# A change to a kernel

A Trainium2 kernel in raw Bass. Each change is traced through the code before it is run; then its result is given, and at the end why.

## The inputs

From the reference program:

~~~python
D_MODEL = 1024
BATCH = 1
SEQ = 256
DEPTH = 2
DEC_BATCH = 8
DEC_SEQ = 16
PAST_LEN = 512
CHUNK = 64
N_A_LAYERS = DEPTH // 2
N_B_LAYERS = DEPTH - N_A_LAYERS
D_FF = 2816
SSM_GROUP = 16
N_GROUPS = D_MODEL // SSM_GROUP
SSM_STATE = 64
DT_MIN = 1e-3
DT_MAX = 1e-1
N_HEADS = 16
HEAD_DIM = D_MODEL // N_HEADS
N_LEFT_CHUNKS = 8
BAND_PAST = N_LEFT_CHUNKS * CHUNK
BAND = (N_LEFT_CHUNKS + 1) * CHUNK
MAX_REL = 128
N_REL = 2 * MAX_REL + 1
EPS = 1e-6
SCALE = HEAD_DIM ** -0.5
NEG_INF = -1e30
kernel_name = 'yoco_s5_chunkband_relbias_encoder_step'
_drawn_inputs = setup_inputs
def setup_inputs(seed: int = 0) -> dict:
    key = jax.random.key(seed)
    ks = jax.random.split(key, 24)
    f32 = jnp.float32
    D = D_MODEL
    def nrm(k, shape, scale):
        return scale * jax.random.normal(k, shape, f32)
    cache_rows = min(BAND_PAST, PAST_LEN)
    ssm_state_shape = (N_A_LAYERS, DEC_BATCH, N_GROUPS, SSM_STATE)
    return {
        'x_prompt': nrm(ks[0], (BATCH, SEQ, D), 1.0),
        'x_sample': nrm(ks[1], (DEC_BATCH, DEC_SEQ, D), 1.0),
        'state_ssm_re': nrm(ks[2], ssm_state_shape, 0.1),
        'state_ssm_im': nrm(ks[3], ssm_state_shape, 0.1),
        'cache_k': nrm(ks[4], (DEC_BATCH, cache_rows, N_HEADS, HEAD_DIM), 1.0),
        'cache_v': nrm(ks[5], (DEC_BATCH, cache_rows, N_HEADS, HEAD_DIM), 1.0),
        'norm_gains': 1.0 + nrm(ks[6], (DEPTH, 6, D), 0.05),
        'ffn1_w_in': nrm(ks[7], (DEPTH, D, 2 * D_FF), D ** -0.5),
        'ffn1_w_out': nrm(ks[8], (DEPTH, D_FF, D), D_FF ** -0.5),
        'ffn2_w_in': nrm(ks[9], (DEPTH, D, 2 * D_FF), D ** -0.5),
        'ffn2_w_out': nrm(ks[10], (DEPTH, D_FF, D), D_FF ** -0.5),
        'ssm_lambda_re': -0.5 * jnp.exp(nrm(ks[11], (N_A_LAYERS, N_GROUPS, SSM_STATE), 0.01)),
        'ssm_lambda_im': math.pi * jnp.broadcast_to(jnp.arange(SSM_STATE, dtype=f32), (N_A_LAYERS, N_GROUPS, SSM_STATE)),
        'ssm_log_step': jax.random.uniform(ks[12], (N_A_LAYERS, N_GROUPS), f32, math.log(DT_MIN), math.log(DT_MAX)),
        'ssm_b_re': nrm(ks[13], (N_A_LAYERS, N_GROUPS, SSM_STATE, SSM_GROUP), (2 * SSM_GROUP) ** -0.5),
        'ssm_b_im': nrm(ks[14], (N_A_LAYERS, N_GROUPS, SSM_STATE, SSM_GROUP), (2 * SSM_GROUP) ** -0.5),
        'ssm_c_re': nrm(ks[15], (N_A_LAYERS, N_GROUPS, SSM_GROUP, SSM_STATE), SSM_STATE ** -0.5),
        'ssm_c_im': nrm(ks[16], (N_A_LAYERS, N_GROUPS, SSM_GROUP, SSM_STATE), SSM_STATE ** -0.5),
        'ssm_d': nrm(ks[17], (N_A_LAYERS, D), 1.0),
        'ssm_w_glu': nrm(ks[18], (N_A_LAYERS, D, 2 * D), D ** -0.5),
        'kv_norm': 1.0 + nrm(ks[19], (D,), 0.05),
        'w_kv': nrm(ks[20], (D, 2 * D), D ** -0.5),
        'attn_w_q': nrm(ks[21], (N_B_LAYERS, D, D), D ** -0.5),
        'attn_w_o': nrm(ks[22], (N_B_LAYERS, D, D), D ** -0.5),
        'attn_rel_bias': nrm(ks[23], (N_B_LAYERS, N_HEADS, N_REL), 0.2),
    }
def setup_inputs(seed=0):
    import zlib
    import numpy as np
    out = dict(_drawn_inputs(seed))
    spreads = {}
    factors = {}
    for name, (base, spread) in spreads.items():
        noise = np.random.default_rng([zlib.crc32(name.encode()), seed]).standard_normal(out[name].shape)
        drawn = base * np.exp(spread * noise) if base else spread * noise
        out[name] = __import__('jax').numpy.asarray(drawn.astype(out[name].dtype))
    for name, factor in factors.items():
        out[name] = (out[name] * factor).astype(out[name].dtype)
    return out
~~~

## The kernel

This version passes the check below. Parts that the changes do not touch are left out, as marked.

~~~python
import math
import numpy as np
import concourse.bass as bass
from concourse import mybir
F32 = mybir.dt.float32
F32R = mybir.dt.float32r
ALU = mybir.AluOpType
ACT = mybir.ActivationFunctionType
AX_X = mybir.AxisListType.X
P = 128
D = 1024
DT = D // P
SEQ = 256
NB = 8
LS = 16
TOK = SEQ + NB * LS
# ... lines 17 to 21 left out
NS = 64
# ... lines 23 to 29 left out
NH = 16
HD = 64
KC = 512
KB = KC // P
KN = KC + LS
NREL = 257
PAD = 128
EPS = 1e-6
SCALE = HD ** -0.5
NEG = -1e30
# ... lines 40 to 42 left out
STAGES = [("in", 22), ("out", 8), ("glu", 8), ("in", 22), ("out", 8), ("kv", 8),
          ("in", 22), ("out", 8), ("q", 4), ("o", 4), ("in", 22), ("out", 8)]
STARTS = [sum(c for _, c in STAGES[:i]) for i in range(len(STAGES) + 1)]
# ... lines 46 to 51 left out
def inputs_of(nc, shapes):
    return {n: nc.dram_tensor(f"in_{n}_dram", s, F32, kind="ExternalInput").ap() for n, s in shapes.items()}
class Link:
    def __init__(self, eng, sem):
        self.eng, self.sem, self.n = eng, sem, 0
    def mark(self, ins):
        self.n += 1
        ins.then_inc(self.sem, 1)
        return self.n
    def settle(self, n=None):
        self.eng.wait_ge(self.sem, self.n if n is None else n)
# ... lines 63 to 65 left out
def build(nc, A, O, scratch):
    base = 16512
    place = {"at": base}
    def sb(name, shape, dt=F32, at=None):
        size = 4 * int(np.prod(shape[1:]))
        if at is None:
            at = place["at"]
            place["at"] += (size + 31) // 32 * 32
        return nc.alloc_sbuf_tensor_at(name, shape, dt, offset=at)
# ... lines 75 to 79 left out
    ident = sb("ident", [P, P])
# ... lines 81 to 83 left out
    consts = sb("consts", [P, 3])
# ... lines 85 to 91 left out
    ffn_temps = place["at"]
# ... lines 93 to 97 left out
    R = place["at"]
# ... lines 99 to 103 left out
    def region(plan, skip=0):
        at = R + 4 * skip
        out = []
        for name, shape, dt in plan:
            out.append(sb(name, shape, dt, at=at))
            at += (4 * int(np.prod(shape[1:])) + 31) // 32 * 32
        assert at <= 229344, (at, name)
        return out
    gain_rows, prow, lstep, table_rev = region([
        ("gain_rows", [112, P], F32), ("prow", [NPAIR, NTAB + 12, P], F32), ("lstep", [NPAIR, 4], F32),
        ("table_rev", [NH, PAD + NREL], F32)], skip=2 * DT * TOK)
    (ssm_t, ssm_m, ssm_ca, ssm_f, ssm_tmp, ssm_e0, ssm_u, b_nat, c_nat, c_z, c_masked, ca_tmp, st_rows, st_in,
     ) = region([
# ... lines 117 to 122 left out
         ("ssm_u", [P, DT, TOK], F32),
# ... lines 124 to 128 left out
         ("st_rows", [P, 2, 2, P], F32),
         ("st_in", [P, 2, NB, NPAIR], F32)])
    st_out = sb("st_out", [P, 2, NB, NPAIR], at=ffn_temps)
    st_prompt = sb("st_prompt", [P, 2, NPAIR], at=ffn_temps + 4 * 2 * NB * NPAIR)
    ssm_g = y
    gv = y[:].rearrange("p a b -> p (a b)").rearrange("p (r j s q) -> p r j s q", r=2, j=HP, s=NC16)
# ... lines 135 to 152 stand in the diff
    def acc(s, h):
        return psum[:, s + 2 * h, 0:TOK]
    names = """const_landed io_landed const_made gain_rows_t tables_t gains_ready
        w_hi_ready w_lo_ready chunk_done acc_read
        x_transposed x_new x_hi_ready x_lo_ready squared sq_added total_ready std_ready rstd_ready
# ... lines 158 to 169 stand in the diff
        kind = STAGES[stage][0]
        if kind == "in":
            w = {0: A["ffn1_w_in"][0], 3: A["ffn2_w_in"][0], 6: A["ffn1_w_in"][1], 10: A["ffn2_w_in"][1]}[stage]
        elif kind == "out":
            w = {1: A["ffn1_w_out"][0], 4: A["ffn2_w_out"][0], 7: A["ffn1_w_out"][1], 11: A["ffn2_w_out"][1]}[stage]
        else:
            w = {"glu": A["ssm_w_glu"], "q": A["attn_w_q"], "o": A["attn_w_o"]}[kind][0] if kind != "kv" else A["w_kv"]
        if kind in ("in", "glu"):
            v = w.rearrange("(k p) (h n) -> h p k n", p=P, h=2)
            return [v[h][:, :, bass.ts(i, P)] for h in range(2)]
        v = w.rearrange("(k p) n -> p k n", p=P)
        if kind == "out":
            return [v[:, h * (FT // 2):(h + 1) * (FT // 2), bass.ts(i, P)] for h in range(2)]
        return [v[:, h * (DT // 2):(h + 1) * (DT // 2), bass.ts(i, 2 * P)] for h in range(2)]
# ... lines 184 to 205 left out
    with nc.Block() as block:
        @block.sync
        def _(sp):
            def load(dst, src, sem):
                sp.dma_start(dst, src).then_inc(sem, 16)
# ... lines 211 to 223 left out
            def weights(stage, first=0, last=None):
                kind, count = STAGES[stage]
                last = count if last is None else last
                def one(i, s, n, wait):
                    if wait:
                        sp.wait_ge(S["w_lo_ready"], n - 1)
                    for dst, src in zip(weight_slot(w_raw[s], kind), weight_source(stage, i)):
                        sp.dma_start(dst, src).then_inc(w_landed[s], 16)
                n0 = STARTS[stage]
                if n0 + first < 2:
                    for i in range(2):
                        one(i, i, n0 + i, False)
                    first = 2
                if first < last:
                    with sp.Fori(first // 2, last // 2) as turn:
                        i = turn * 2
                        for s in range(2):
                            one(i + s, s, i + (n0 + s), True)
            weights(0, 0, 2)
            sp.wait_ge(S["trp_made"], 1)
            sp.dma_start(scratch["bias"], table_rev[:]).then_inc(S["trp_stored"], 16)
            sp.wait_ge(S["trp_stored"], 16)
            skew = bass.AP(tensor=scratch["bias"].tensor, offset=PAD, ap=[[PAD + NREL, NH], [-1, P], [1, SEQ]])
            sp.dma_start(scratch["tiles"], skew).then_inc(S["trp_stored"], 16)
# ... lines 248 to 250 left out
            sp.wait_ge(S["chunk_done"], STARTS[2])
# ... lines 252 to 255 left out
            for ri, n in enumerate(("state_ssm_re", "state_ssm_im")):
                load(st_rows[:, ri], A[n][0].rearrange("(t b) (j g) s -> (b j) t (g s)", t=2, g=2), S["ssm_landed"])
            sp.wait_ge(S["sout_ready"], 1)
            for ri, n in enumerate(("ssm_re_s", "ssm_im_s")):
                sp.dma_start(O[n][0].rearrange("(t b) (j g) s -> (b j) t (g s)", t=2, g=2), st_rows[:, ri]).then_inc(S["stored"], 16)
            for ri, n in enumerate(("ssm_re_p", "ssm_im_p")):
                sp.dma_start(O[n][0, 0].rearrange("(j g) s -> j (g s)", g=2), c_masked[0:NPAIR, ri]).then_inc(S["stored"], 16)
            weights(2, 4)
            weights(3)
            weights(4)
            weights(5)
            weights(6, 0, 4)
            sp.wait_ge(S["kv_copied_v"], DT * TT // 4)
            sp.wait_ge(S["kv_copied_a"], DT * TT // 4)
            kvo = [kv_tok[:, :, w * D:(w + 1) * D] for w in range(2)]
            for w, (np_, ns_) in enumerate((("k_p", "k_s"), ("v_p", "v_s"))):
                sp.dma_start(O[np_][0].rearrange("(t p) h d -> p t (h d)", p=P), kvo[w][:, 0:2]).then_inc(S["stored"], 16)
                sp.dma_start(O[ns_].rearrange("b l h d -> (b l) (h d)"), kvo[w][:, 2]).then_inc(S["stored"], 16)
            sp.dma_start(scratch["v"].rearrange("(t p) d -> p t d", p=P), kvo[1]).then_inc(S["stored"], 16)
            sp.dma_start(scratch["kT"].rearrange("p (m t) -> p m t", m=DT), kvT[:, 0:DT, :]).then_inc(S["stored"], 16)
# ... lines 276 to 317 stand in the diff
            ov = x_out[:]
            sp.wait_ge(S["out_copied_v"], TT)
            sp.wait_ge(S["out_copied_a"], TT)
            sp.dma_start(O["y_prompt"][0].rearrange("(t p) d -> p t d", p=P), ov[:, 0:2]).then_inc(S["stored"], 16)
            sp.dma_start(O["y_sample"].rearrange("b l d -> (b l) d"), ov[:, 2]).then_inc(S["stored"], 16)
            sp.wait_ge(S["stored"], 16 * 12)
        @block.scalar
        def _(act):
            link = Link(act, S["act_link"])
            def split_hi(s, n, kind, wait_used):
                act.wait_ge(w_landed[s], ((n - s) * 16) + 32)
                if wait_used:
                    act.wait_ge(S["chunk_done"], n - 1)
                z = slot_size(kind)
                act.activation(w_hi[s][:, 0:z], w_raw[s][:, 0:z], ACT.Copy).then_inc(S["w_hi_ready"], 1)
            def prepare_next(stage, i, s):
                kind, count = STAGES[stage]
                split_hi(s, i + (STARTS[stage] + 2), kind, True)
# ... lines 336 to 352 left out
            def root(j):
# ... lines 354 to 356 left out
                act.activation(std[:], psum[:, TOT, 0:TOK], ACT.Sqrt, bias=consts[:, 0:1], scale=1.0 / D).then_inc(S["std_ready"], 1)
            def split_x(name, col, xn0, norm):
                for m in range(DT):
                    act.wait_ge(S["x_new"], xn0 + m + 1)
                    act.activation(x_hi[:, m, :], x[:, m, :], ACT.Copy, scale=gain(col + m)).then_inc(S["x_hi_ready"], 1)
# ... lines 362 to 368 left out
            def out_step(norm):
                def f(m, s, n):
                    act.wait_ge(S["acc_read"], n + 1)
                    square(y[:, bass.ds(m, 1), :] if not isinstance(m, int) else y[:, m:m + 1, :], m + norm * DT, s)
                return f
            def glu_step(norm):
                def f(m, s, n):
                    act.wait_ge(S["chunk_done"], n + 1)
# ... lines 377 to 379 left out
            def o_step(norm):
                def f(i, s, n):
                    act.wait_ge(S["acc_read"], n + 1)
# ... lines 383 to 397 left out
            act.activation(row[COS], row[ANG], ACT.Sin, bias=consts[0:NPAIR, 1:2], scale=-1.0).then_inc(S["rows_made"], 1)
# ... lines 399 to 410 left out
            for m in range(DT):
                act.wait_ge(S["u_scaled"], m + 1)
                act.activation(ssm_u[:, m, :], scaled[:, m % 2, :], ACT.Copy, scale=gain(gain_col(0, 2, m))).then_inc(S["u_ready"], 1)
            act.wait_ge(S["st_tr"], 1)
            act.activation(st_in[:].rearrange("p r b j -> p (r b j)"), psum[:, 7, :], ACT.Copy).then_inc(S["st_copied"], 1)
            for half in range(2):
                for ri in range(2):
# ... lines 418 to 421 left out
                    act.activation(c_z[:, ri, :], psum[:, 5 + ri, :], ACT.Copy, scale=(1.0, -1.0)[ri]).then_inc(S["cz_ready"], 1)
                for s in range(QL):
                    for ri in range(2):
# ... lines 425 to 427 left out
                        act.activation(ssm_t[:, s, ri, :], psum[:, 5 + ri, :], ACT.Copy).then_inc(S["z_copied"], 1)
                for t2 in range(HT // 2):
                    act.wait_ge(S["f_mm"], half * 2 + t2 + 1)
                    fv = ssm_f[:].rearrange("p r (t j) n -> p t r j n", j=4)
                    for j in range(4):
                        for ri in range(2):
                            src = psum[:, j, 0:4 * NQ].rearrange("p (t r n) -> p r t n", t=2, r=2)[:, ri]
                            act.activation(fv[:, 2 * t2:2 * t2 + 2, ri, j, :], src, ACT.Copy).then_inc(S["f_copied"], 1)
                for t in range(HT):
                    m = half * HT + t
                    act.wait_ge(S["y_mm"], m + 1)
                    act.activation(ssm_u[:, m, :].rearrange("p (n r) -> p n r", r=QL),
                                   psum[:, 5 + t % 2, 0:TOK].rearrange("p (r n) -> p n r", r=QL), ACT.Gelu_apprx_tanh).then_inc(S["y_gelu"], 1)
            act.wait_ge(S["st_tr2"], 1)
            link(act.activation(st_rows[:].rearrange("p r t n -> p (r t n)"), psum[:, 7, :], ACT.Copy))
            act.activation(c_masked[0:NPAIR].rearrange("p r g n -> p (r g n)"), psum[0:NPAIR, 4, 0:2 * P], ACT.Copy).then_inc(S["sout_ready"], 1)
            for m in range(DT):
                act.activation(x_hi[:, m, :], ssm_u[:, m, :], ACT.Copy).then_inc(S["x_hi_ready"], 1)
# ... lines 446 to 455 left out
            act.wait_ge(S["chunk_done"], STARTS[6])
            for m in range(DT):
                act.activation(x_hi[:, m, :], x[:, m, :], ACT.Copy, scale=gain(SPLITS[3] + m)).then_inc(S["x_hi_ready"], 1)
            for g in range(2 * DT * TT // 4):
                if g % 2:
                    act.wait_ge(S["kv_tr"], g + 1)
                    act.activation(kv_dst(g), psum[:, 5 + g % 3, :], ACT.Copy).then_inc(S["kv_copied_a"], 1)
            steps(6, silu_step(2))
            steps(7, out_step(7))
            root(7)
# ... lines 466 to 490 stand in the diff
            steps(9, o_step(9))
            root(9)
            split_x("ffn2b", SPLITS[5], 5 * DT, 10)
            root(10)
            steps(10, silu_step(3))
            steps(11, out_step(11))
            root(11)
            for g in range(2 * TT):
                if g % 2:
                    act.wait_ge(S["out_tr"], g + 1)
                    act.activation(out_dst(g), psum[:, 5 + g % 3, :], ACT.Copy).then_inc(S["out_copied_a"], 1)
        @block.vector
        def _(dve):
            link = Link(dve, S["dve_link"])
            tt, stt, ts = dve.tensor_tensor, dve.scalar_tensor_tensor, dve.tensor_scalar
# ... lines 506 to 524 left out
            def root(j):
                dve.wait_ge(S["std_ready"], j + 1)
                dve.reciprocal(rstd[:], std[:]).then_inc(S["rstd_ready"], 1)
                dve.wait_ge(S["rstd_ready"], j + 1)
            def in_step(t):
                def f(i, s, n):
                    c = t * FT + 1
                    dve.wait_ge(S["chunk_done"], n + 1)
                    tt(gate_s[:], acc(s, 0), rstd[:], ALU.mult).then_inc(S["gate_scaled"], 1)
                    tt(up_s[:], acc(s, 1), rstd[:], ALU.mult).then_inc(S["acc_read"], 1)
                    dve.wait_ge(S["acc_read"], n + 1)
                    dve.wait_ge(S["silu_ready"], i + c)
                    tt(h_full[:], act_s[:], up_s[:], ALU.mult).then_inc(S["h_full_ready"], 1)
                    tt(tile(h_hi, i), act_s[:], up_s[:], ALU.mult).then_inc(S["h_full_ready"], 1)
# ... lines 539 to 542 left out
            def out_step(m, s, n):
                dve.wait_ge(S["chunk_done"], n + 1)
                dve.tensor_copy(tile(y, m), acc(s, 0)).then_inc(S["acc_read"], 1)
            def glu_step(m, s, n):
                dve.wait_ge(S["chunk_done"], n + 1)
                dve.wait_ge(S["sig_ready"], m + 1)
                tt(tile(y, m), acc(s, 0), act_s[:], ALU.mult).then_inc(S["acc_read"], 1)
            def o_step(i, s, n):
                dve.wait_ge(S["chunk_done"], n + 1)
                dve.tensor_copy(tile(y, i * 2), acc(s, 0))
                dve.tensor_copy(tile(y, i * 2 + 1), acc(s, 1)).then_inc(S["acc_read"], 1)
            def scaled_step(dst):
                def f(i, s, n):
                    dve.wait_ge(S["chunk_done"], n + 1)
                    tt(tile(dst, i * 2), acc(s, 0), rstd[:], ALU.mult)
                    tt(tile(dst, i * 2 + 1), acc(s, 1), rstd[:], ALU.mult).then_inc(S["acc_read"], 1)
# ... lines 559 to 588 left out
            dve.tensor_copy(table_rev[:, 0:PAD], table_rev[:, PAD:PAD + 1].broadcast_to([NH, PAD])).then_inc(S["trp_made"], 1)
# ... lines 590 to 665 left out
            for half in range(2):
# ... lines 667 to 674 left out
                for s in range(QL):
# ... lines 676 to 683 left out
                    for g in range(2):
                        rows = slice(g * NS, (g + 1) * NS)
                        link.mark(tt(zn[rows, 0, :, g, :], zt[0][rows], zt[1][rows], ALU.subtract))
                    for g in range(2):
                        rows = slice(g * NS, (g + 1) * NS)
# ... lines 689 to 703 left out
                    dve.tensor_copy(scaled[:, 0, 0:1], consts[:, 0:1]).then_inc(S["m_ready"], 1)
# ... lines 705 to 736 left out
                dve.tensor_copy(scaled[:, 0, 0:1], consts[:, 0:1]).then_inc(S["g_ready"], 1)
# ... lines 738 to 754 left out
                dve.wait_ge(S["kv_tr"], g + 1)
                dve.tensor_copy(kv_dst(g), psum[:, 5 + g % 3, :]).then_inc(S["kv_copied_v"], 1)
            dve.wait_ge(S["stored"], 16 * 10)
            steps(6, in_step(2))
            steps(7, out_step)
            root(7)
# ... lines 761 to 796 stand in the diff
                        rows = slice(g * HD, (g + 1) * HD)
# ... lines 798 to 835 stand in the diff
            steps(9, o_step)
            root(9)
            advance(gains, gain_col(1, 3, 0), 4, "ffn2b", SPLITS[5])
            root(10)
            steps(10, in_step(3))
# ... lines 841 to 847 left out
        def _(pool):
            pool.memset(ones[:], 1.0).then_inc(S["const_made"], 1)
            pool.memset(consts[:, 0:1], EPS).then_inc(S["const_made"], 1)
            pool.memset(consts[:, 1:2], math.pi / 2).then_inc(S["const_made"], 1)
            pool.memset(consts[:, 2:3], 0.0).then_inc(S["const_made"], 1)
            pool.wait_ge(S["const_made"], 4)
            def sums(j0, j1):
                def one(j):
# ... lines 856 to 858 left out
                    pool.tensor_tensor(ssum[:], sq[:, 0, :], consts[:, 2:3].broadcast_to([P, TOK]), ALU.add).then_inc(S["sq_added"], 1)
                    for m in range(1, DT):
                        pool.wait_ge(S["squared"], j * DT + (m + 1))
                        pool.wait_ge(S["sq_added"], j * DT + m)
                        pool.tensor_tensor(ssum[:], ssum[:], sq[:, m % 2, :], ALU.add).then_inc(S["sq_added"], 1)
# ... lines 864 to 889 left out
        def _(pe):
            link = Link(pe, S["pe_link"])
            mm, tr = pe.matmul, pe.transpose
            def chunk(stage, s, n, parts=None, gate=None):
# ... lines 894 to 897 left out
                if not isinstance(n, int) or n >= 2:
                    pe.wait_ge(S["acc_read"], n - 1)
# ... lines 900 to 951 left out
            for half in range(2):
# ... lines 953 to 985 left out
                for t2 in range(HT // 2):
                    if half or t2:
                        pe.wait_ge(S["f_copied"], 8 * (half * 2 + t2))
                    for t in range(2):
                        m = t0 + 2 * t2 + t
                        um = ssm_u[:, m, :].rearrange("p (n r) -> p r n", r=QL)
                        for ri in range(2):
                            c = (t * 2 + ri) * NQ
                            for r in range(QL):
                                for j in range(4):
                                    rows = slice(32 * j, 32 * j + 32)
# ... lines 997 to 1001 left out
                for t in range(HT):
# ... lines 1003 to 1005 left out
                    bank = 5 + t % 2
# ... lines 1007 to 1022 left out
            for i in range(4):
                tr(psum[:, 7, i * P:(i + 1) * P], st_out[:].rearrange("p r b j -> p (r b j)")[:, i * P:(i + 1) * P], ident[:])
            for ri in range(2):
                ins = tr(psum[0:NPAIR, TOT, ri * P:(ri + 1) * P], st_prompt[:, ri, :], ident[:])
# ... lines 1027 to 1034 left out
            pe.wait_ge(S["acc_read"], STARTS[6])
            for g in range(2 * DT * TT // 4):
                if g >= 3:
                    pe.wait_ge(S["kv_copied_a" if (g - 3) % 2 else "kv_copied_v"], (g - 3) // 2 + 1)
                for a in range(4):
                    ins = tr(psum[:, 5 + g % 3, a * P:(a + 1) * P], kvT[:, (g % 4) * 4 + a, (g // 4) * P:(g // 4 + 1) * P], ident[:])
                ins.then_inc(S["kv_tr"], 1)
            products(6, x_gate("ffn1b"))
# ... lines 1043 to 1085 stand in the diff
                            n = P if kb < KB else LS
# ... lines 1087 to 1113 stand in the diff
            products(11, (S["h_ready"], 3 * FT + 1))
            total(11)
            for g in range(2 * TT):
                if g < 2:
                    pe.wait_ge(S["x_new"], 6 * DT + 4 * (g + 1))
                if g >= 3:
                    pe.wait_ge(S["out_copied_a" if (g - 3) % 2 else "out_copied_v"], (g - 3) // 2 + 1)
                for a in range(4):
                    m = (g % 2) * 4 + a
                    ins = tr(psum[:, 5 + g % 3, a * P:(a + 1) * P], x[:, m, (g // 2) * P:(g // 2 + 1) * P], ident[:])
                ins.then_inc(S["out_tr"], 1)
_OUTS = [("y_prompt", (1, SEQ, D)), ("y_sample", (NB, LS, D)), ("ssm_re_p", (1, 1, NG, NS)), ("ssm_im_p", (1, 1, NG, NS)),
         ("k_p", (1, SEQ, NH, HD)), ("v_p", (1, SEQ, NH, HD)), ("ssm_re_s", (1, NB, NG, NS)), ("ssm_im_s", (1, NB, NG, NS)),
         ("k_s", (NB, LS, NH, HD)), ("v_s", (NB, LS, NH, HD))]
def kernel(**inputs):
# ... lines 1129 to 1140 left out
    scratch = {"bias": nc.dram_tensor("scratch_bias", [NH, PAD + NREL], F32).ap(),
               "tiles": nc.dram_tensor("scratch_tiles", [NH, P, SEQ], F32).ap(),
               "kT": nc.dram_tensor("scratch_kT", [P, DT * TOK], F32).ap(),
               "v": nc.dram_tensor("scratch_v", [TOK, D], F32).ap()}
# ... lines 1145 to 1147 left out
~~~

## The check

Each version is built for the chip and then run in the instruction-level simulator with its race detector on. The run must end, and the outputs must be finite and agree with the reference within bounds. A version can fail by a data race, a semaphore race, a deadlock, NaN or inf, wrong values, a read of memory that it has not written, or a refusal by the build. The simulator fills memory that was never written with NaN and refuses most reads of bytes that still belong to an earlier tile.

## Change 1, to the kernel above

~~~diff
--- before.py
+++ after.py
@@ -135,18 +135,19 @@
     kvT = sb("kvT", [P, 2 * DT, TOK], at=R + 2 * 4 * DT * TOK)
     kv_tok = sb("kv_tok", [P, TT, 2 * D], at=R + 2 * 4 * DT * TOK + 4 * 2 * DT * TOK)
     qT = y
-    (k_raw, prob, probT, oT, v_raw, kT, q_blk, bias_s, row_s) = region([
-        ("k_raw", [P, KB, D], F32), ("prob", [P, 2, KN], F32), ("probT", [P, 2, (KB + 1) * P], F32),
-        ("oT", [P, DT, TOK], F32), ("v_raw", [P, KB + 1, D], F32), ("kT", [P, DT, KN], F32),
-        ("q_blk", [P, DT, 2, LS], F32), ("bias_s", [P, 2, KN], F32), ("row_s", [P, 2, 4], F32)])
-    at = R
+    k_raw, v_raw, kT, oT = region([("k_raw", [P, KB, D], F32), ("v_raw", [P, KB + 1, D], F32), ("kT", [P, DT, KN], F32),
+                                   ("oT", [P, DT, TOK], F32)], skip=2 * DT * TOK)
+    bias_s = sb("bias_s", [P, 2, KN], at=ffn_temps)
+    prob, probT, q_blk, row_s = region([("prob", [P, 2, KN], F32), ("probT", [P, 2, (KB + 1) * P], F32),
+                                        ("q_blk", [P, DT, 2, LS], F32), ("row_s", [P, 2, 4], F32)])
+    at = R + 2 * 4 * DT * TOK
     kTp = sb("kTp", [P, 2, SEQ], at=at)
     v_p = sb("v_p", [P, 2, 2, P], at=at + 2048)
-    bias_p = sb("bias_p", [P, 2, 2, SEQ], at=at + 4096)
-    prob_p = sb("prob_p", [P, 2, 3 * P], at=at + 10240)
-    probT_p = sb("probT_p", [P, 2, 3 * P], at=at + 13312)
-    row_p = sb("row_p", [P, 2, 8], at=at + 16384)
-    q_p = sb("q_p", [P, 2, SEQ], at=at + 16512)
+    bias_p = sb("bias_p", [P, 2, 2, 3 * P], at=at + 4096)
+    probT_p = sb("probT_p", [P, 2, 3 * P], at=at + 10240)
+    q_p = sb("q_p", [P, 2, SEQ], at=at + 13312)
+    row_p = sb("row_p", [P, 2, 2, 6], at=at + 15360)
+    prob_p = sb("prob_p", [P, 2, 2, 3 * P], at=ffn_temps)
     x_out = sb("x_out", [P, TT, D], at=R)
     psum = nc.alloc_psum_tensor("psum", [P, 8, 512], F32)
     TOT = 4
@@ -158,12 +159,13 @@
         exp_in sin_in scaled_ready gate_scaled silu_ready h_full_ready h_ready sig_ready kv_done kv_tr kv_copied_v kv_copied_a stored
         ssm_landed rows_made rows_raw tab_tr u_scaled u_ready cz_masked cz_tr cz_ready zn_ready z_tr z_copied m_mm m_ready ca_ready
         f_mm f_copied st_tr st_copied g_ready y_mm y_gelu st_tr2 sout_ready
-        trp_made trp_stored bias_landed bias_ready att_free k_used v_used v_landed kn_landed kt_tr kt_copied_v kt_copied_a q_ready pt4_copied soft_made recip_made qp_ready psoft_made precip_made bias_masked
+        trp_made trp_stored bias_landed bias_ready att_free k_used v_used kn_landed kt_tr kt_copied_v kt_copied_a q_ready pt4_copied soft_made recip_made qp_ready psoft_made precip_made bias_masked
         scored soft_in exped prob_ready p_tr pt_copied pv_done o_ready
         pp_free bp_used pscored psoft pexped pprob pp_tr ppt_copied ppv po_ready att_done
         out_tr out_copied_v out_copied_a dve_link act_link pool_link pe_link""".split()
     S = {n: nc.alloc_semaphore(n) for n in names}
     w_landed = [nc.alloc_semaphore(f"w_landed{s}") for s in range(2)]
+    v_landed = [nc.alloc_semaphore(f"v_landed{s}") for s in range(2)]
     k_landed = [nc.alloc_semaphore(f"k_landed{s}") for s in range(KB)]
     p_landed = [nc.alloc_semaphore(f"p_landed{s}") for s in range(2)]
     def weight_source(stage, i):
@@ -276,42 +278,56 @@
             weights(6, 4)
             weights(7)
             weights(8)
-            weights(9)
             sp.wait_ge(S["stored"], 16 * 10)
             sp.wait_ge(S["trp_stored"], 32)
-            sp.wait_ge(S["chunk_done"], STARTS[9])
+            sp.wait_ge(S["chunk_done"], STARTS[8])
             tb = scratch["tiles"]
-            for h in range(NH):
-                load(bias_s[(h % 8) * LS:(h % 8 + 1) * LS, h // 8, 384:KN], tb[h, 0:LS, 0:KN - 384], S["bias_landed"])
             ks = A["cache_k"].rearrange("b (t p) h d -> (b t) p (h d)", p=P)
             vs = A["cache_v"].rearrange("b (t p) h d -> b p t (h d)", p=P)
             kTs = scratch["kT"].rearrange("p (m t) -> p m t", m=DT)
-            def stream_loads(b):
+            def load_k(b, first=False):
                 for kb in range(KB):
-                    if not isinstance(b, int):
+                    if not first:
                         sp.wait_ge(S["kt_tr"], b * 8 + (2 * kb - 6))
                     sp.dma_start(k_raw[:, kb, :], ks[bass.ds(b * KB + kb, 1)].rearrange("o p d -> (o p) d")).then_inc(k_landed[kb], 16)
-                if not isinstance(b, int):
-                    sp.wait_ge(S["pv_done"], b * 2)
+            def load_new_k(b, first=False):
+                if not first:
+                    sp.wait_ge(S["scored"], b * 2)
                 sp.dma_start(kT[:, :, KC:KN], kTs[:, :, bass.ds(b * LS + SEQ, LS)]).then_inc(S["kn_landed"], 16)
-                sp.dma_start(v_raw[:, 0:KB, :], vs[bass.ds(b, 1)].rearrange("o p t d -> (o p) t d")).then_inc(S["v_landed"], 16)
-                sp.dma_start(v_raw[0:LS, KB, :], scratch["v"][bass.ds(b * LS + SEQ, LS), :]).then_inc(S["v_landed"], 16)
-            stream_loads(0)
-            with sp.Fori(1, NB) as b:
-                stream_loads(b)
-            sp.wait_ge(S["o_ready"], 2 * NB + 1)
+            def load_v(b, first=False):
+                for hh in range(2):
+                    cols = slice(hh * 512, (hh + 1) * 512)
+                    if not first:
+                        sp.wait_ge(S["pv_done"], b * 2 + (hh - 1))
+                    sp.dma_start(v_raw[:, 0:KB, cols], vs[bass.ds(b, 1), :, :, cols].rearrange("o p t d -> (o p) t d")).then_inc(v_landed[hh], 16)
+                    sp.dma_start(v_raw[0:LS, KB, cols], scratch["v"][bass.ds(b * LS + SEQ, LS), cols]).then_inc(v_landed[hh], 16)
+            load_k(0, True)
+            load_new_k(0, True)
+            for h in range(NH):
+                load(bias_s[(h % 8) * LS:(h % 8 + 1) * LS, h // 8, 384:KN], tb[h, 0:LS, 0:KN - 384], S["bias_landed"])
+            load_v(0, True)
+            weights(9)
+            load_k(1)
+            with sp.Fori(1, NB - 1) as b:
+                load_new_k(b)
+                load_k(b + 1)
+                load_v(b)
+            load_new_k(NB - 1)
+            load_v(NB - 1)
+            sp.wait_ge(S["kt_tr"], 8 * NB)
             kp = scratch["kT"].rearrange("p (m t) -> m p t", m=DT)
             vp = scratch["v"][0:SEQ, :].rearrange("(t p) (m n) -> m p t n", p=P, n=P)
             def prompt_loads(j, s):
                 load(kTp[:, s, :], kp[bass.ds(j, 1)].rearrange("o p t -> (o p) t")[:, 0:SEQ], p_landed[s])
                 load(v_p[:, s], vp[bass.ds(j, 1)].rearrange("o p t n -> (o p) t n"), p_landed[s])
-                load(bias_p[:, s], tb[bass.ds(j * 2, 2)].rearrange("h r k -> r h k"), p_landed[s])
+                load(bias_p[:, s, :, 0:P], tb[bass.ds(j * 2, 2), :, P:2 * P].rearrange("h r k -> r h k"), p_landed[s])
+                load(bias_p[:, s, :, P:3 * P], tb[bass.ds(j * 2, 2)].rearrange("h r k -> r h k"), p_landed[s])
             for s in range(2):
                 prompt_loads(s, s)
             with sp.Fori(1, DT // 2) as turn:
                 j = turn * 2
                 for s in range(2):
-                    sp.wait_ge(S["po_ready"], (j + (s - 1)) * 2)
+                    sp.wait_ge(S["ppv"], (j + (s - 1)) * 2)
                     prompt_loads(j + s, s)
             weights(10)
             weights(11)
@@ -466,25 +482,60 @@
             split_x("q", SPLITS[4], 4 * DT, 8)
             root(8)
             steps(8, nothing)
-            with act.Fori(0, NB) as b:
-                for kb in range(KB):
-                    act.wait_ge(S["kt_tr"], b * 8 + (2 * kb + 2))
-                    act.activation(kT[:, 4:8, kb * P:(kb + 1) * P], psum[:, 6, :].rearrange("p (a c) -> p a c", c=P), ACT.Copy).then_inc(S["kt_copied_a"], 1)
+            def copy_kt(b, kb):
+                act.wait_ge(S["kt_tr"], b * 8 + (2 * kb + 2))
+                act.activation(kT[:, 4:8, kb * P:(kb + 1) * P], psum[:, 5 + 2 * (kb % 2), :].rearrange("p (a c) -> p a c", c=P),
+                               ACT.Copy).then_inc(S["kt_copied_a"], 1)
+            def stream(b, more):
                 for hh in range(2):
                     act.wait_ge(S["soft_in"], b * 2 + (hh + 1))
                     act.activation(prob[:, hh, :], prob[:, hh, :], ACT.Exp, bias=row_s[:, hh, 0:1],
                                    accum_out=row_s[:, hh, 1:2]).then_inc(S["exped"], 1)
+                    if more:
+                        act.wait_ge(S["scored"], b * 2 + 2)
+                        copy_kt(b + 1, hh)
+                if more:
+                    copy_kt(b + 1, 2)
                 for hh in range(2):
                     act.wait_ge(S["p_tr"], b * 2 + (hh + 1))
-                    act.activation(probT[:, hh, 0:KC], psum[:, 7, :], ACT.Copy).then_inc(S["pt_copied"], 1)
-            with act.Fori(0, DT) as j:
+                    act.activation(probT[:, hh, 0:KC], psum[:, 2 * hh, :], ACT.Copy).then_inc(S["pt_copied"], 1)
+                if more:
+                    copy_kt(b + 1, 3)
+            for kb in range(KB):
+                copy_kt(0, kb)
+            with act.Fori(0, NB - 1) as b:
+                stream(b, True)
+            stream(NB - 1, False)
+            def copy_q(j, s):
+                act.activation(q_p[:, s:s + 1, :], qT[:, bass.ds(j, 1), 0:SEQ], ACT.Copy).then_inc(S["qp_ready"], 1)
+            def exps(j, s):
                 for hh in range(2):
                     act.wait_ge(S["psoft"], j * 2 + (hh + 1))
                     for T in range(2):
                         c0, c1 = ((0, P), (P, 3 * P))[T]
-                        ins = act.activation(prob_p[:, hh, c0:c1], prob_p[:, hh, c0:c1], ACT.Exp, bias=row_p[:, hh, T:T + 1],
-                                             accum_out=row_p[:, hh, 2 + T:3 + T])
+                        ins = act.activation(prob_p[:, s, hh, c0:c1], prob_p[:, s, hh, c0:c1], ACT.Exp, bias=row_p[:, s, hh, T:T + 1],
+                                             accum_out=row_p[:, s, hh, 2 + T:3 + T])
                     ins.then_inc(S["pexped"], 1)
+            def pair(j, s, more, more_q):
+                for hh in range(2):
+                    act.wait_ge(S["pp_tr"], j * 2 + (hh + 1))
+                    act.activation(probT_p[:, hh, :], psum[:, 4 + hh, 0:3 * P], ACT.Copy).then_inc(S["ppt_copied"], 1)
+                if more:
+                    exps(j + 1, 1 - s)
+                if more_q:
+                    copy_q(j + 2, s)
+                for hh in range(2):
+                    rows = slice(hh * HD, (hh + 1) * HD)
+                    act.wait_ge(S["ppv"], j * 2 + (hh + 1))
+                    act.activation(oT[rows, bass.ds(j, 1), 0:SEQ], psum[rows, 6 + hh, 0:SEQ].unsqueeze(1), ACT.Copy).then_inc(S["po_ready"], 1)
+            for s in range(2):
+                copy_q(s, s)
+            exps(0, 0)
+            with act.Fori(0, DT // 2 - 1) as turn:
+                for s in range(2):
+                    pair(turn * 2 + s, s, True, True)
+            pair(DT - 2, 0, True, False)
+            pair(DT - 1, 1, False, False)
             act.wait_ge(S["po_ready"], 2 * DT)
             for m in range(DT):
                 act.activation(x_hi[:, m, :], oT[:, m, :], ACT.Copy).then_inc(S["x_hi_ready"], 1)
@@ -761,36 +812,38 @@
             advance(half_gains, gain_col(1, 1, 0), 3, "q", SPLITS[4])
             root(8)
             steps(8, scaled_step(qT))
-            link(dve.memset(q_blk[:], 0.0))
-            dve.tensor_copy(row_s[:, 0, 3:4], consts[:, 0:1]).then_inc(S["scored"], 1)
-            dve.wait_ge(S["bias_landed"], 16 * NH)
-            for hh in range(2):
-                link.mark(dve.tensor_copy(bias_s[:, hh, 0:384], bias_s[:, hh, 384:385].broadcast_to([P, 384])))
-            link.settle()
-            dve.tensor_copy(row_s[:, 1, 3:4], consts[:, 0:1]).then_inc(S["o_ready"], 1)
-            with dve.Fori(0, NB) as b:
-                dve.wait_ge(S["scored"], b * 2 + 1)
+            def copy_q(b):
                 for g in range(2):
                     rows = slice(g * HD, (g + 1) * HD)
                     ins = dve.tensor_copy(q_blk[rows, :, g, :], qT[rows, :, bass.ds(b * LS + SEQ, LS)])
                 ins.then_inc(S["q_ready"], 1)
-                for kb in range(KB):
-                    dve.wait_ge(S["kt_tr"], b * 8 + (2 * kb + 1))
-                    dve.tensor_copy(kT[:, 0:4, kb * P:(kb + 1) * P], psum[:, 5, :].rearrange("p (a c) -> p a c", c=P)).then_inc(S["kt_copied_v"], 1)
-                for hh in range(2):
-                    dve.wait_ge(S["scored"], b * 2 + (hh + 2))
+            def copy_kt(b, kb):
+                dve.wait_ge(S["kt_tr"], b * 8 + (2 * kb + 1))
+                dve.tensor_copy(kT[:, 0:4, kb * P:(kb + 1) * P],
+                                psum[:, 4 + 2 * (kb % 2), :].rearrange("p (a c) -> p a c", c=P)).then_inc(S["kt_copied_v"], 1)
+            def stream(b, more):
+                for hh in range(2):
+                    dve.wait_ge(S["scored"], b * 2 + (hh + 1))
                     sc = psum[:, 2 * hh:2 * hh + 2, :].rearrange("p a b -> p (a b)")[:, 0:KN]
                     stt(prob[:, hh, :], sc, SCALE, bias_s[:, hh, :], ALU.mult, ALU.add).then_inc(S["soft_made"], 1)
                     dve.wait_ge(S["soft_made"], b * 2 + (hh + 1))
                     dve.tensor_reduce(row_s[:, hh, 0:1], prob[:, hh, :], AX_X, ALU.max, negate=True).then_inc(S["soft_in"], 1)
-                for hh in range(2):
+                if more:
+                    copy_q(b + 1)
+                for hh in range(2):
+                    if more:
+                        copy_kt(b + 1, hh)
                     dve.wait_ge(S["exped"], b * 2 + (hh + 1))
                     dve.reciprocal(row_s[:, hh, 2:3], row_s[:, hh, 1:2]).then_inc(S["recip_made"], 1)
                     dve.wait_ge(S["recip_made"], b * 2 + (hh + 1))
                     ts(prob[:, hh, :], prob[:, hh, :], row_s[:, hh, 2:3], None, ALU.mult).then_inc(S["prob_ready"], 1)
+                if more:
+                    copy_kt(b + 1, 2)
                 for hh in range(2):
                     dve.wait_ge(S["p_tr"], b * 2 + (hh + 1))
-                    dve.tensor_copy(probT[0:LS, hh, KC:KC + P], psum[0:LS, TOT, 0:P]).then_inc(S["pt4_copied"], 1)
+                    dve.tensor_copy(probT[0:LS, hh, KC:KC + P], psum[0:LS, 2 * hh + 1, 2 * P:3 * P]).then_inc(S["pt4_copied"], 1)
+                if more:
+                    copy_kt(b + 1, 3)
                 for hh in range(2):
                     dve.wait_ge(S["pv_done"], b * 2 + (hh + 1))
                     for g in range(2):
@@ -798,38 +851,44 @@
                         src = psum[rows, 2 * hh + 1, P:2 * P].rearrange("p (a g i) -> p a g i", g=2, i=LS)[:, :, g, :]
                         ins = dve.tensor_copy(oT[rows, 4 * hh:4 * hh + 4, bass.ds(b * LS + SEQ, LS)], src)
                     ins.then_inc(S["o_ready"], 1)
-            with dve.Fori(0, DT // 2) as turn:
-                jj = turn * 2
+            link(dve.memset(q_blk[:], 0.0))
+            copy_q(0)
+            for kb in range(KB):
+                copy_kt(0, kb)
+            dve.wait_ge(S["bias_landed"], 16 * NH)
+            for hh in range(2):
+                link.mark(dve.tensor_copy(bias_s[:, hh, 0:384], bias_s[:, hh, 384:385].broadcast_to([P, 384])))
+            link.settle()
+            with dve.Fori(0, NB - 1) as b:
+                stream(b, True)
+            stream(NB - 1, False)
+            def soft(j, s):
+                dve.wait_ge(p_landed[s], (j - s) * 32 + 64)
+                link_masked = [dve.memset(bias_p[0:HD, s, :, c * P - HD:c * P], NEG) for c in (1, 3)]
+                link_masked[-1].then_inc(S["bias_masked"], 1)
+                dve.wait_ge(S["bias_masked"], j + 1)
+                for hh in range(2):
+                    dve.wait_ge(S["pscored"], j * 2 + (hh + 1))
+                    stt(prob_p[:, s, hh, :], psum[:, 2 * s + hh, 0:3 * P], SCALE, bias_p[:, s, hh, :], ALU.mult,
+                        ALU.add).then_inc(S["psoft_made"], 1)
+                    dve.wait_ge(S["psoft_made"], j * 2 + (hh + 1))
+                    dve.tensor_reduce(row_p[:, s, hh, 0:1], prob_p[:, s, hh, 0:P], AX_X, ALU.max, negate=True)
+                    dve.tensor_reduce(row_p[:, s, hh, 1:2], prob_p[:, s, hh, P:3 * P], AX_X, ALU.max, negate=True).then_inc(S["psoft"], 1)
+            def pair(j, s, more):
+                for hh in range(2):
+                    dve.wait_ge(S["pexped"], j * 2 + (hh + 1))
+                    dve.reciprocal(row_p[:, s, hh, 4:6], row_p[:, s, hh, 2:4]).then_inc(S["precip_made"], 1)
+                    dve.wait_ge(S["precip_made"], j * 2 + (hh + 1))
+                    ts(prob_p[:, s, hh, 0:P], prob_p[:, s, hh, 0:P], row_p[:, s, hh, 4:5], None, ALU.mult)
+                    ts(prob_p[:, s, hh, P:3 * P], prob_p[:, s, hh, P:3 * P], row_p[:, s, hh, 5:6], None, ALU.mult).then_inc(S["pprob"], 1)
+                if more:
+                    soft(j + 1, 1 - s)
+            soft(0, 0)
+            with dve.Fori(0, DT // 2 - 1) as turn:
                 for s in range(2):
-                    dve.tensor_copy(q_p[:, s:s + 1, :], qT[:, bass.ds(jj + s, 1), 0:SEQ]).then_inc(S["qp_ready"], 1)
-                    dve.wait_ge(p_landed[s], jj * 24 + 48)
-                    dve.memset(bias_p[0:HD, s, :, SEQ - HD:SEQ], NEG).then_inc(S["bias_masked"], 1)
-                    dve.wait_ge(S["bias_masked"], jj + (s + 1))
-                    for hh in range(2):
-                        c = 2 * s + hh
-                        dve.wait_ge(S["pscored"], jj * 2 + (c + 1))
-                        stt(prob_p[:, hh, 0:P], psum[:, hh, 0:P], SCALE, bias_p[:, s, hh, P:2 * P], ALU.mult, ALU.add)
-                        stt(prob_p[:, hh, P:3 * P], psum[:, hh, P:3 * P], SCALE, bias_p[:, s, hh, :], ALU.mult,
-                            ALU.add).then_inc(S["psoft_made"], 1)
-                        dve.wait_ge(S["psoft_made"], jj * 2 + (c + 1))
-                        dve.tensor_reduce(row_p[:, hh, 0:1], prob_p[:, hh, 0:P], AX_X, ALU.max, negate=True)
-                        dve.tensor_reduce(row_p[:, hh, 1:2], prob_p[:, hh, P:3 * P], AX_X, ALU.max, negate=True).then_inc(S["psoft"], 1)
-                    for hh in range(2):
-                        c = 2 * s + hh
-                        dve.wait_ge(S["pexped"], jj * 2 + (c + 1))
-                        dve.reciprocal(row_p[:, hh, 4:6], row_p[:, hh, 2:4]).then_inc(S["precip_made"], 1)
-                        dve.wait_ge(S["precip_made"], jj * 2 + (c + 1))
-                        ts(prob_p[:, hh, 0:P], prob_p[:, hh, 0:P], row_p[:, hh, 4:5], None, ALU.mult)
-                        ts(prob_p[:, hh, P:3 * P], prob_p[:, hh, P:3 * P], row_p[:, hh, 5:6], None, ALU.mult).then_inc(S["pprob"], 1)
-                    for hh in range(2):
-                        c = 2 * s + hh
-                        dve.wait_ge(S["pp_tr"], jj * 2 + (c + 1))
-                        dve.tensor_copy(probT_p[:, hh, :], psum[:, 2 + hh, 0:3 * P]).then_inc(S["ppt_copied"], 1)
-                    for hh in range(2):
-                        c = 2 * s + hh
-                        rows = slice(hh * HD, (hh + 1) * HD)
-                        dve.wait_ge(S["ppv"], jj * 2 + (c + 1))
-                        dve.tensor_copy(oT[rows, bass.ds(jj + s, 1), 0:SEQ], psum[rows, 5 + hh, 0:SEQ].unsqueeze(1)).then_inc(S["po_ready"], 1)
+                    pair(turn * 2 + s, s, True)
+            pair(DT - 2, 0, True)
+            pair(DT - 1, 1, False)
             for m in range(DT):
                 dve.wait_ge(S["x_hi_ready"], split_base["o"] + m + 1)
                 tt(x_lo[:, m, :], oT[:, m, :], x_hi[:, m, :].bitcast(F32), ALU.subtract).then_inc(S["x_lo_ready"], 1)
@@ -1043,43 +1102,44 @@
             products(7, (S["h_ready"], 2 * FT + 1))
             total(7)
             products(8, x_gate("q"), 8)
-            with pe.Fori(0, NB) as b:
-                for kb in range(KB):
-                    for g in range(2):
-                        if g == 0:
-                            pe.wait_ge(k_landed[kb], b * 16 + 16)
-                        if kb:
-                            pe.wait_ge(S["kt_copied_a" if g else "kt_copied_v"], b * KB + kb)
-                        elif g == 0:
-                            pe.wait_ge(S["acc_read"], STARTS[9])
-                        for a in range(4):
-                            c = (g * 4 + a) * P
-                            ins = tr(psum[:, 5 + g, a * P:(a + 1) * P], k_raw[:, kb, c:c + P], ident[:])
-                        ins.then_inc(S["kt_tr"], 1)
+            def transpose_k(b, kb, first=False):
+                for g in range(2):
+                    if g == 0:
+                        pe.wait_ge(k_landed[kb], b * 16 + 16)
+                    if not first or kb >= 2:
+                        pe.wait_ge(S["kt_copied_a" if g else "kt_copied_v"], b * KB + (kb - 1))
+                    for a in range(4):
+                        c = (g * 4 + a) * P
+                        ins = tr(psum[:, 4 + 2 * (kb % 2) + g, a * P:(a + 1) * P], k_raw[:, kb, c:c + P], ident[:])
+                    ins.then_inc(S["kt_tr"], 1)
+            def stream(b, more, first=False):
                 for n in ("kt_copied_a", "kt_copied_v"):
                     pe.wait_ge(S[n], b * KB + KB)
                 pe.wait_ge(S["kn_landed"], b * 16 + 16)
                 pe.wait_ge(S["q_ready"], b + 1)
-                pe.wait_ge(S["o_ready"], b * 2 + 1)
-                for hh in range(2):
+                for hh in range(2):
+                    if not first:
+                        pe.wait_ge(S["o_ready"], b * 2 + (hh - 1))
                     for a in range(4):
                         lhs = q_blk[:, 4 * hh + a].rearrange("p g i -> p (g i)")
                         rows = slice(32 * a, 32 * a + 32)
                         mm(psum[rows, 2 * hh, :], lhs, kT[:, 4 * hh + a, 0:KC], start=True, stop=True)
                         ins = mm(psum[rows, 2 * hh + 1, 0:LS], lhs, kT[:, 4 * hh + a, KC:KN], start=True, stop=True)
                     ins.then_inc(S["scored"], 1)
+                if more:
+                    for kb in range(KB - 1):
+                        transpose_k(b + 1, kb)
                 for hh in range(2):
                     pe.wait_ge(S["prob_ready"], b * 2 + (hh + 1))
-                    if hh:
-                        pe.wait_ge(S["pt_copied"], b * 2 + 1)
-                        pe.wait_ge(S["pt4_copied"], b * 2 + 1)
                     for kb in range(KB):
-                        tr(psum[:, 7, kb * P:(kb + 1) * P], prob[:, hh, kb * P:(kb + 1) * P], ident[:])
-                    tr(psum[0:LS, TOT, 0:P], prob[:, hh, KC:KN], ident[:]).then_inc(S["p_tr"], 1)
-                pe.wait_ge(S["v_landed"], b * 32 + 32)
+                        tr(psum[:, 2 * hh, kb * P:(kb + 1) * P], prob[:, hh, kb * P:(kb + 1) * P], ident[:])
+                    tr(psum[0:LS, 2 * hh + 1, 2 * P:3 * P], prob[:, hh, KC:KN], ident[:]).then_inc(S["p_tr"], 1)
+                if more:
+                    transpose_k(b + 1, KB - 1)
                 for hh in range(2):
                     pe.wait_ge(S["pt_copied"], b * 2 + (hh + 1))
                     pe.wait_ge(S["pt4_copied"], b * 2 + (hh + 1))
+                    pe.wait_ge(v_landed[hh], b * 32 + 32)
                     for a in range(4):
                         c = (4 * hh + a) * P
                         for kb in range(KB + 1):
@@ -1087,27 +1147,47 @@
                             ins = mm(psum[:, 2 * hh + 1, P + 32 * a:P + 32 * a + 32], v_raw[0:n, kb, c:c + P],
                                      probT[0:n, hh, kb * P + 32 * a:kb * P + 32 * a + 32], start=(kb == 0), stop=(kb == KB))
                     ins.then_inc(S["pv_done"], 1)
-            with pe.Fori(0, DT // 2) as turn:
-                jj = turn * 2
+            pe.wait_ge(S["acc_read"], STARTS[9])
+            for kb in range(KB):
+                transpose_k(0, kb, True)
+            stream(0, True, True)
+            with pe.Fori(1, NB - 1) as b:
+                stream(b, True)
+            stream(NB - 1, False)
+            def score(j, s):
+                pe.wait_ge(p_landed[s], (j - s) * 32 + 64)
+                pe.wait_ge(S["qp_ready"], j + 1)
+                for hh in range(2):
+                    rows = slice(hh * HD, (hh + 1) * HD)
+                    bank = 2 * s + hh
+                    mm(psum[:, bank, 0:P], q_p[rows, s, 0:P], kTp[rows, s, 0:P], start=True, stop=True)
+                    mm(psum[:, bank, P:3 * P], q_p[rows, s, P:2 * P], kTp[rows, s, :], start=True, stop=True).then_inc(S["pscored"], 1)
+            def pair(j, s, more, first=False):
+                if more:
+                    score(j + 1, 1 - s)
+                for hh in range(2):
+                    pe.wait_ge(S["pprob"], j * 2 + (hh + 1))
+                    for a in range(3):
+                        ins = tr(psum[:, 4 + hh, a * P:(a + 1) * P], prob_p[:, s, hh, a * P:(a + 1) * P], ident[:])
+                    ins.then_inc(S["pp_tr"], 1)
+                for hh in range(2):
+                    rows = slice(hh * HD, (hh + 1) * HD)
+                    if not first:
+                        pe.wait_ge(S["po_ready"], j * 2 + (hh - 1))
+                    pe.wait_ge(S["ppt_copied"], j * 2 + (hh + 1))
+                    mm(psum[rows, 6 + hh, 0:P], v_p[:, s, 0, rows], probT_p[:, hh, 0:P], start=True, stop=True)
+                    mm(psum[rows, 6 + hh, P:2 * P], v_p[:, s, 0, rows], probT_p[:, hh, P:2 * P], start=True, stop=False)
+                    mm(psum[rows, 6 + hh, P:2 * P], v_p[:, s, 1, rows], probT_p[:, hh, 2 * P:3 * P], start=False,
+                       stop=True).then_inc(S["ppv"], 1)
+            pe.wait_ge(S["o_ready"], 2 * NB)
+            score(0, 0)
+            for s in range(2):
+                pair(s, s, True, s == 0)
+            with pe.Fori(1, DT // 2 - 1) as turn:
                 for s in range(2):
-                    pe.wait_ge(p_landed[s], jj * 24 + 48)
-                    pe.wait_ge(S["qp_ready"], jj + (s + 1))
-                    for hh in range(2):
-                        rows = slice(hh * HD, (hh + 1) * HD)
-                        mm(psum[:, hh, 0:P], q_p[rows, s, 0:P], kTp[rows, s, 0:P], start=True, stop=True)
-                        mm(psum[:, hh, P:3 * P], q_p[rows, s, P:2 * P], kTp[rows, s, :], start=True, stop=True).then_inc(S["pscored"], 1)
-                    for hh in range(2):
-                        pe.wait_ge(S["pprob"], jj * 2 + (2 * s + hh + 1))
-                        for a in range(3):
-                            ins = tr(psum[:, 2 + hh, a * P:(a + 1) * P], prob_p[:, hh, a * P:(a + 1) * P], ident[:])
-                        ins.then_inc(S["pp_tr"], 1)
-                    for hh in range(2):
-                        rows = slice(hh * HD, (hh + 1) * HD)
-                        pe.wait_ge(S["ppt_copied"], jj * 2 + (2 * s + hh + 1))
-                        mm(psum[rows, 5 + hh, 0:P], v_p[:, s, 0, rows], probT_p[:, hh, 0:P], start=True, stop=True)
-                        mm(psum[rows, 5 + hh, P:2 * P], v_p[:, s, 0, rows], probT_p[:, hh, P:2 * P], start=True, stop=False)
-                        mm(psum[rows, 5 + hh, P:2 * P], v_p[:, s, 1, rows], probT_p[:, hh, 2 * P:3 * P], start=False,
-                           stop=True).then_inc(S["ppv"], 1)
+                    pair(turn * 2 + s, s, True)
+            pair(DT - 2, 0, True)
+            pair(DT - 1, 1, False)
             products(9, x_gate("o"))
             total(9)
             products(10, x_gate("ffn2b"), 10)
~~~

### Trace

1. Hunks in order.
- Layout: `k_raw`, `v_raw`, `kT`, `oT` move to R+24576. `prob`, `probT`, `q_blk`, `row_s` sit at R. `bias_s`, later `prob_p`, sit at `ffn_temps`. Prompt buffers sit at R+24576, with `bias_p` widened to 3P and `prob_p`, `row_p` given two slots.
- Semaphores: `v_landed` becomes a pair.
- SP: cache loads start at `chunk_done` STARTS[8], `weights(9)` moves behind them, V is loaded in halves, and prompt loads wait on `ppv`.
- ACT: K copies for b+1 interleave with batch b; ACT takes over `q_p`, `probT_p` and the prompt `oT` copies.
- DVE: the same interleaving; the seed increments of `scored` and `o_ready` go.
- PE: K transposes use banks 4-7, probability transposes use banks 0-3, and prompt scores use banks 2s+hh.

2. Bytes. 4·DT·TOK = 12288. k_raw 16384 + v_raw 20480 + kT 16896 + oT 12288 = 66048, so the region ends at R+90624. The old plan ended at R+80672. R is left out, so the total cannot be formed. At R: 4224 + 5120 + 1024 + 32 = 10400. Prompt: kTp 0-2048, v_p to 4096, bias_p (6144) to 10240, probT_p to 13312, q_p to 15360, row_p (96) to 15456. All of that lies inside k_raw's 16384 and nothing overlaps.

3. Do the early loads hit live data in stage 8? SP first waits for `stored` 160. The stores are 4 SSM, 4 K/V and 2 scratch, so all ten are in and kvT, kv_tok and scratch are settled. `chunk_done` STARTS[8] means the stage 7 products have finished, and PE matmuls complete in program order. `bias_s` takes 4224 bytes of `ffn_temps`; lines 93 to 97 that fill this area are left out, as are the placement of x_hi and h. The printed uses of `gate_s`, `up_s`, `act_s` belong to in and glu steps, and the results of those before stage 7 precede stage 7's products. No printed line shows a conflict.

4. Does moving `weights(9)` hang stage 8? Before it stand waits on `stored`, `trp_stored` and stage 7's `chunk_done`, then loads marked `first` that wait for nothing. Its own waits, `w_lo_ready` n-1, concern splits two chunks earlier. `split_hi` runs two chunks ahead, so stage 9's first two splits come in stage 8 and no attention step is needed. `load_k(1)`, which does need attention, comes after.

5. SP reuse. `load_k(1)` waits `kt_tr` 8+2kb-6 = 2, 4, 6, 8: both transposes of that block. At b=3, `load_new_k` waits `scored` 6, batch 2 scored; `load_k(4)` waits 26 to 32, batch 3's transposes; `load_v(3)` waits `pv_done` 5 then 6, matching batch 2's halves. The last trip, b=6, loads K of 7, and the tail loads new K and V of 7. Each `v_landed[hh]` gets 32 per batch and PE waits b·32+32. Only one batch is in flight per semaphore, so the full counts are sound.

6. Banks of the K pipeline. Block kb uses 4+2(kb%2) and the bank after it. First trip: kb 2 waits for 1 copy, kb 3 for 2. At b=1, kb 0 waits 3, which is batch 0's kb 2, the last user of banks 4/5; kb 1 waits 4. At b=7, kb 3 waits 30, batch 7's kb 1. DVE reads the even bank and ACT the odd one, so no pair shares a bank. Bank 4's former `TOT` read by ACT lies behind `std_ready`, `rstd`, and `acc_read` STARTS[9].

7. Can `kT` or `q_blk` change under a score? ACT has `act.wait_ge(S["scored"], b * 2 + 2)` before `copy_kt(b + 1, hh)`. DVE passes `scored` 2b+2 in its hh=1 turn before `copy_q(b + 1)` and its K copies. Both are held back.

8. Banks 0-3 in a batch. Scores fill bank 2hh and columns 0:16 of 2hh+1. Transposes then overwrite 2hh and use 256:384 of 2hh+1, behind `prob_ready`. PV uses 128:256, behind both probT copies, so the PE write does not meet their reads. Its start flags clear the bank's bits, but the four accumulation groups run one after another. The next batch waits `o_ready` 2b-1 then 2b; with the seed increment removed, batch 0 hh 0 is exactly count 1.

9. Is there a waiting cycle inside `stream(b, True)`? PE: scores, K transposes 0-2, P transposes, K transpose 3, PV. K transpose 2 needs K copy 0 from both engines. ACT does exp 0, copy 0, exp 1, copy 1; DVE does both softmax inputs, copy 0, probability 0, copy 1, probability 1. None of these needs a later PE step. Both take copy 2 next, then probT, then copy 3. The order agrees and drains. The final `stream(NB - 1, False)` drops the K transposes on PE and the K copies on ACT and DVE alike.

10. First reads and removed barriers. `link(dve.memset(q_blk[:], 0.0))` precedes `copy_q(0)`, separating the memset from the copies and following the qT writes. That memset over R follows stage 8's last `chunk_done`. `bias_s` has the full 256 wait and `link.settle()`. ACT's `copy_q` reads qT; the order runs through `acc_read`, PE, and `kt_tr`. q_p overlays k_raw after ACT has seen `kt_tr` 64.

11. DVE itself waits only for `kt_tr` 63 in the stream, while row_p at 15360 lies in the block read by the 64th transpose group. Is that a race? `soft` first waits `p_landed`, and SP issued those loads after `sp.wait_ge(S["kt_tr"], 8 * NB)`. That line closes it. `prob_p` over `bias_s` is DVE after its own completed `soft_made`.

12. Prompt loop. Four loads give 64, and the wait gives 64, 64, 128, 128 for j = 0 to 3. j=2 reload waits `ppv` 2 and j=3 waits 4: K, V and bias of that slot are consumed. Score j+1 uses the other two banks, whose earlier scores fed `pprob` of j-1. The row tiles 0 and 64 write different banks. PV waits `po_ready` 2j-1 and 2j, omitted only for j=0. `copy_q(j + 2, s)` follows `pp_tr` of j, hence score j. `prob_p[1-s]` is rewritten after `pscored` j+1, behind the older transposes in PE order.

13. Prompt waiting order: score(j+1), pprob(j), transposes, ACT probT copies, exps(j+1), copy_q(j+2), output copies. DVE supplies `soft(j + 1, 1 - s)` after pprob(j), before exps(j+1) needs it. Trips: PE runs 0, 1, then 2-5, 6, 7; ACT and DVE run 0-5, 6, 7. Copies of q total 8.

14. Values. `bias_p` 0:128 holds tile columns 128:256 and 128:384 holds 0:256, as the two old stt calls used. Masks at 64:128 and 320:384 equal the old 192:256 seen through both. Each stt has one PSUM input. ACT's oT copies and DVE's earlier columns both precede the x_hi split, through `o_ready` 16 and `po_ready` 16.

15. Forecast: no fault follows from the printed lines. The riskiest new access is the cache and bias loading during stage 8; the h overlay is held by `sp.wait_ge(S["chunk_done"], STARTS[8])`, while hidden users of `ffn_temps` remain the chief doubt. The version should pass.

Verdict before the run: it passes the check (chance of passing: 82 in 100).

### Result

The version passed the check.

## Why change 1 passed

A near version failed with a data race:

~~~text
PsumBankConflict: PSUM bank conflict (core 0): DVE READ(psum) and the earlier PE WRITE(psum) both use PSUM bank 3, partitions 0-31, and nothing orders them: the earlier instruction is PE instruction #6702 and engine DVE is only synchronized with PE instructions through #6692.
Prior Instruction I-7589 :  PE Matmult out=[dt.float32@psum_set+1536:[[4096, 32], [1, 16]]] in=[dt.float32@kT_102_set+2624:[[4224, 128], [1, 16]], dt.float32@q_blk_107_set+128:[[256, 128], [1, 32]]] start_tensor_calc=True stop_tensor_calc=True tile_size=(128, 32) tile_position=(0, 0) 
[cut]
~~~

From that version to this one:

~~~diff
--- before.py
+++ after.py
@@ -1113,5 +1113,5 @@
                         ins = tr(psum[:, 4 + 2 * (kb % 2) + g, a * P:(a + 1) * P], k_raw[:, kb, c:c + P], ident[:])
                     ins.then_inc(S["kt_tr"], 1)
-            def stream(b, more):
+            def stream(b, more, first=False):
                 for n in ("kt_copied_a", "kt_copied_v"):
                     pe.wait_ge(S[n], b * KB + KB)
@@ -1119,4 +1119,6 @@
                 pe.wait_ge(S["q_ready"], b + 1)
                 for hh in range(2):
+                    if not first:
+                        pe.wait_ge(S["o_ready"], b * 2 + (hh - 1))
                     for a in range(4):
                         lhs = q_blk[:, 4 * hh + a].rearrange("p g i -> p (g i)")
@@ -1136,5 +1138,4 @@
                     transpose_k(b + 1, KB - 1)
                 for hh in range(2):
-                    pe.wait_ge(S["o_ready"], b * 2 + hh)
                     pe.wait_ge(S["pt_copied"], b * 2 + (hh + 1))
                     pe.wait_ge(S["pt4_copied"], b * 2 + (hh + 1))
@@ -1150,5 +1151,6 @@
             for kb in range(KB):
                 transpose_k(0, kb, True)
-            with pe.Fori(0, NB - 1) as b:
+            stream(0, True, True)
+            with pe.Fori(1, NB - 1) as b:
                 stream(b, True)
             stream(NB - 1, False)
@@ -1171,5 +1173,6 @@
                 for hh in range(2):
                     rows = slice(hh * HD, (hh + 1) * HD)
-                    pe.wait_ge(S["po_ready"], j * 2 + hh)
+                    if not first:
+                        pe.wait_ge(S["po_ready"], j * 2 + (hh - 1))
                     pe.wait_ge(S["ppt_copied"], j * 2 + (hh + 1))
                     mm(psum[rows, 6 + hh, 0:P], v_p[:, s, 0, rows], probT_p[:, hh, 0:P], start=True, stop=True)
@@ -1179,5 +1182,7 @@
             pe.wait_ge(S["o_ready"], 2 * NB)
             score(0, 0)
-            with pe.Fori(0, DT // 2 - 1) as turn:
+            for s in range(2):
+                pair(s, s, True, s == 0)
+            with pe.Fori(1, DT // 2 - 1) as turn:
                 for s in range(2):
                     pair(turn * 2 + s, s, True)
~~~

The easiest break is PE scoring batch b into a bank from which DVE is still copying batch b-1's output. Head half hh uses bank 2hh+1 for both: the new-key scores fill columns 0:16, and PV results lie in 128:256. DVE's last reader ends with `ins.then_inc(S["o_ready"], 1)`. Here PE issues `pe.wait_ge(S["o_ready"], b * 2 + (hh - 1))` before the scores: at b=1 counts 1 and 2, batch 0's two copies. Batch 0 skips it.

The near version waited `b * 2 + hh` only before PV, after the scores were written. Its message fits: output `psum_set+1536` is bank 3, column 0; `kT` offset 2624 is 4·528+512 and `q_blk` offset 128 is 4·32, so hh=1, a=0. If #6692 is PV's last matmul, #6702 is ten later: eight for hh=0, then two. The message does not name the DVE instruction; the `oT` copy is likely.

The rule is in the message and the Trainium skill's PSUM page: two engines on one bank and quadrant need ordering even at disjoint columns. The old kernel had `pe.wait_ge(S["o_ready"], b * 2 + 1)` before the scores, with a seed increment. The pass settles nothing about the chip.

The trace in hindsight. The forecast was right. Step 8 decided it: "The next batch waits `o_ready` 2b-1 then 2b", with batch 1's first wait at count 1. That is the line the near version lacked ahead of its scores. 

Step 15 names the loads during stage 8 as riskiest, while the near run broke at the score wait. Step 2's total and the placements behind steps 3 and 10 rest on left-out lines, as does the `steps` order in step 4. The pass settles those doubts for the checker, the `ffn_temps` overlay included.

To carry over. When a pipelining change lets PE start the next batch's scores in PSUM banks whose last reader is another engine, check that the wait on that reader stands before the first write to the bank, not before a later one, and that its count names the same half of the previous batch.
